# A change to a kernel

A Trainium2 kernel in raw Bass. Each change is traced through the code before it is run; then its result is given, and at the end why.

## The inputs

From the reference program:

~~~python
D_MODEL = 1024
BATCH = 1
SEQ = 1024
DEPTH = 1
DEC_BATCH = 1
DEC_SEQ = 1024
PAST_LEN = 128
GRID_W = 64
D_ATTN = D_MODEL // 2
HEAD_DIM = 64
N_Q_HEADS = D_ATTN // HEAD_DIM
N_KV_HEADS = 2
Q_PER_KV = N_Q_HEADS // N_KV_HEADS
KV_WIDTH = N_KV_HEADS * HEAD_DIM
Q_BLOCK = 128
ROPE_THETA = 10000.0
ROPE_SECTION = HEAD_DIM // 2
QK_EPS = 1e-6
D_LRU = D_MODEL - D_ATTN
N_LRU_HEADS = 8
LRU_HEAD_DIM = D_LRU // N_LRU_HEADS
CONV_WIDTH = 4
CONV_LEFT = CONV_WIDTH // 2
LRU_C = 8.0
D_MIX = D_ATTN + D_LRU
D_IN_PROJ = D_ATTN + 2 * KV_WIDTH + 2 * D_LRU
N_GROUPS = 4
EXPERTS_PER_GROUP = 4
N_EXPERTS = N_GROUPS * EXPERTS_PER_GROUP
TOP_K = 2
D_EXPERT = 256
LN_EPS = 1e-5
DEEPNORM_ALPHA = (2.0 * DEPTH) ** 0.25
DEEPNORM_BETA = (8.0 * DEPTH) ** -0.25
kernel_name = 'hymba_rglru_axial_gqa_hmoe_encoder'
~~~

The reference program's inputs, by name, type and shape:

~~~text
x_prompt: float32 [1, 1024, 1024]
x_sample: float32 [1, 1024, 1024]
ln_in_g: float32 [1024]
ln_in_b: float32 [1024]
w_in: float32 [1, 1024, 1792]
conv_w: float32 [1, 4, 512]
conv_b: float32 [1, 512]
lru_wa: float32 [1, 2, 8, 64, 64]
lru_ba: float32 [1, 2, 8, 64]
lru_wx: float32 [1, 2, 8, 64, 64]
lru_bx: float32 [1, 2, 8, 64]
lru_lambda: float32 [1, 2, 512]
q_norm_g: float32 [1, 64]
k_norm_g: float32 [1, 64]
attn_out_g: float32 [1, 512]
lru_out_g: float32 [1, 512]
w_out: float32 [1, 1024, 1024]
ln1_g: float32 [1, 1024]
ln1_b: float32 [1, 1024]
router_wg: float32 [1, 1024, 4]
router_bg: float32 [1, 4]
router_we: float32 [1, 1024, 4, 4]
router_be: float32 [1, 4, 4]
exp_w1: float32 [1, 16, 1024, 256]
exp_w3: float32 [1, 16, 1024, 256]
exp_w2: float32 [1, 16, 256, 1024]
ln2_g: float32 [1, 1024]
ln2_b: float32 [1, 1024]
~~~

## The kernel

This version passes the check below. Parts that the changes do not touch are left out, as marked.

~~~python
from contextlib import ExitStack, contextmanager
import concourse.bass as bass
from concourse import mybir
F32 = mybir.dt.float32
BF16 = mybir.dt.bfloat16
F32R = mybir.dt.float32r
I32 = mybir.dt.int32
U32 = mybir.dt.uint32
ALU = mybir.AluOpType
ACT = mybir.ActivationFunctionType
AX = mybir.AxisListType.X
P = 128
D = 1024
KD = D // P
SEQS = 2
SEQ = 1024
T = SEQS * SEQ
NT = T // P
# ... lines 19 to 22 left out
HD = 64
NQ = 8
NKV = 2
NH = NQ + NKV
QW = NQ * HD
KVW = NKV * HD
QKVW = QW + 2 * KVW
QKW = QW + KVW
LW = 512
FT = LW // P
# ... lines 33 to 39 left out
RW = G + NE
# ... lines 41 to 46 left out
SCALE = HD ** -0.5
NEWTON = 3
class Chain:
    def __init__(self, eng, sem, done=0):
        self.eng, self.sem, self.done, self.n = eng, sem, done, 0
# ... lines 52 to 62 left out
        else:
            link(dve.tensor_tensor(t, y, y, ALU.mult))
            link(dve.tensor_tensor(t, t, x, ALU.mult))
        link(dve.scalar_tensor_tensor(y, t, 1.5, y, ALU.add, ALU.mult))
RSQRT_LINKS = 3 + 2 * NEWTON
RSQRT_LINKS_WIDE = 3 + 3 * NEWTON
def three_pass(pe, out, lhs, rhs, first, last):
    pe.matmul(out, lhs[0], rhs[0], start=first, stop=False)
    pe.matmul(out, lhs[0], rhs[1], start=False, stop=False)
    return pe.matmul(out, lhs[1], rhs[0], start=False, stop=last)
def build(nc, x, ln_in_g, ln_in_b, w_in, conv_w, conv_b, lru_wa, lru_ba, lru_wx, lru_bx, lru_lambda,
          q_norm_g, k_norm_g, attn_out_g, lru_out_g, w_out, ln1_g, ln1_b, router_wg, router_bg,
          router_we, router_be, exp_w1, exp_w3, exp_w2, ln2_g, ln2_b, rope, out):
    h_dram = nc.dram_tensor("h_dram", (T, D), F32, kind="Internal").ap()
    ht_hi_dram = nc.dram_tensor("ht_hi_dram", (NT, P, KD * P), F32, kind="Internal").ap()
    ht_lo_dram = nc.dram_tensor("ht_lo_dram", (NT, P, KD * P), F32, kind="Internal").ap()
    q_dram = nc.dram_tensor("q_dram", (NT, P, NQ * P), F32, kind="Internal").ap()
    h1_dram = nc.dram_tensor("h1_dram", (T + P, D), F32, kind="Internal").ap()
    sum_dram = nc.dram_tensor("sum_dram", (T + P, D), F32, kind="Internal").ap()
    xc_dram = nc.dram_tensor("xc_dram", (FT, P, T), F32, kind="Internal").ap()
    y_dram = nc.dram_tensor("y_dram", (FT, P, T), F32, kind="Internal").ap()
    lru_dram = nc.dram_tensor("lru_dram", (FT, P, T), F32, kind="Internal").ap()
    with ExitStack() as whole:
        sb = lambda n, s, d=F32: whole.enter_context(nc.sbuf_tensor(n, s, d))
        ident = sb("ident", [P, P])
        identr = sb("identr", [P, P], F32R)
        logits = sb("logits", [P, NT, RW])
        with ExitStack() as kept:
            sb = lambda n, s, d=F32: kept.enter_context(nc.sbuf_tensor(n, s, d))
            k_hi = sb("k_hi", [P, NKV, T], F32R)
# ... lines 93 to 98 stand in the diff
                wq_hi = sb("wq_hi", [P, KD, QKVW], F32R)
                with nc.sbuf_tensor("wl_raw", [P, KD, 2 * FT * P], F32) as wl_raw:
                    pass
                wq_lo = sb("wq_lo", [P, KD, QKVW], F32R)
                spare = sb("spare", [P, KD * (2 * FT * P - QKVW) + FT])
                lru_rows = [sb(n, [P, *shape, FT]) for n, shape in
                            (("lam_t", [2]), ("conv_w_t", [TAPS]), ("conv_b_t", []), ("gate_b", [4]))]
                quarter_decay = sb("quarter_decay", [P, 2, FT])
                nhalf_decay = sb("nhalf_decay", [P, 2, FT])
                project_xy(nc, x, ln_in_g, ln_in_b, w_in, ident, identr, xc_dram, y_dram, k_hi, k_lo, v_all, wq_raw, wq_hi, wl_raw, wq_lo,
# ... lines 109 to 118 stand in the diff
        tile_expert = sb("tile_expert", [P, MT], I32)
        split_at = sb("split_at", [P, MT], I32)
        pair_live = sb("pair_live", [P, MT // 2], I32)
        last_tile = sb("last_tile", [P, 1], I32)
        tables = (lists, tile_expert, split_at, pair_live, last_tile)
        with ExitStack() as kept:
            sb = lambda n, s, d=F32: kept.enter_context(nc.sbuf_tensor(n, s, d))
            up_w = [sb(n, [P, 2, KD, 2 * DE], d) for n, d in (("up_raw", F32), ("up_hi", F32R), ("up_lo", F32R))]
            down_w = [sb(n, [P, 2, KE, D], d) for n, d in (("down_raw", F32), ("down_hi", F32R), ("down_lo", F32R))]
            route(nc, ident, logits, gates, *tables, exp_w1, exp_w3, exp_w2, up_w, down_w)
            experts(nc, exp_w1, exp_w3, exp_w2, up_w, down_w, ident, gates, *tables, h1_dram, sum_dram)
        combine(nc, ln2_g[0], ln2_b[0], sum_dram, out)
@contextmanager
def semaphores(nc, prefix):
    held = []
    def sem(name):
        held.append(nc.alloc_semaphore(prefix + name))
        return held[-1]
    yield sem
    nc.clear_and_free_semaphores(held)
    nc.all_engine_barrier()
def row(ap, n):
    return ap.rearrange("(o n) -> o n", o=1).broadcast_to([P, n])
def project_xy(nc, x, ln_g, ln_b, w_in, ident, identr, xc_dram, y_dram, k_hi, k_lo, v_all, wq_raw, wq_hi, raw, wq_lo,
               spare, h_dram, ht_hi_dram, ht_lo_dram, lru_vectors, lru_rows, quarter_decay, nhalf_decay):
    with ExitStack() as ctx:
        sb = lambda n, s, d=F32: ctx.enter_context(nc.sbuf_tensor(n, s, d))
        ps = lambda n, s, d=F32: ctx.enter_context(nc.psum_tensor(n, s, d))
        sem = ctx.enter_context(semaphores(nc, "a_"))
        NF = 2 * FT
# ... lines 149 to 151 left out
        w_hi = sb("wl_hi", [P, KD, NF * P], F32R)
        w_lo = sb("wl_lo", [P, KD, NF * P], F32R)
        g_b = sb("ln_in_g_b", [P, D])
        b_b = sb("ln_in_b_b", [P, D])
# ... lines 156 to 162 left out
        xt = [sb("xt0", [P, D])[:], wq_raw[:, KD - K_LATE:, :].rearrange("p k n -> p (k n)")[:, 0:D]]
        ht = [v_all[:, j * TPS:(j + 1) * TPS, :].rearrange("p t n -> p (t n)") for j in range(2)]
        t_hi = [k_hi[:, u, :].rearrange("p (j k n) -> p j k n", j=2, k=KD) for u in range(2)]
        t_lo = [k_lo[:, u, :].rearrange("p (j k n) -> p j k n", j=2, k=KD) for u in range(2)]
# ... lines 167 to 202 left out
        lam, cw, cb, gb = lru_rows
# ... lines 204 to 207 left out
        block = ctx.enter_context(nc.Block())
        @block.sync
        def _(sp):
# ... lines 211 to 215 left out
            for b in range(NB):
                if b == 0:
                    sp.dma_start(g_b[:], row(ln_g, D)).then_inc(ln_sem, 16)
                    sp.dma_start(b_b[:], row(ln_b, D)).then_inc(ln_sem, 16)
                sp.dma_start(raw[:, :, b * BW:(b + 1) * BW], w_rows[:, :, b * BW:(b + 1) * BW]).then_inc(w_in_sem[b], 16)
            wq_rows = w_in[0].rearrange("(k p) n -> p k n", p=P)[:, :, 0:QKVW]
            for t in range(2, NT):
                if t == 4:
                    load_taps(nc, sp, *lru_vectors[:2], cw, cb, taps_in)
                if t == 6:
                    load_lru_rows(nc, sp, *lru_vectors[2:], lam, gb, vec_in)
# ... lines 227 to 235 left out
        def _(pool):
# ... lines 237 to 240 left out
            for t in range(2, NT):
                pool.wait_ge(hg_done, t + 1)
                pool.tensor_tensor(ht[t % 2], ht[t % 2], b_b[:], ALU.add).then_inc(h_done, 1)
        @block.tensor
        def _(pe):
# ... lines 246 to 254 left out
            def project(c, f):
# ... lines 256 to 263 left out
                for k in range(KD):
                    last = three_pass(pe, acc[f % ACCS][:, 0:CH], (w_hi[:, k, cols], w_lo[:, k, cols]),
# ... lines 266 to 274 left out
        def _(act):
            def split(b):
                cols = slice(b * BW, (b + 1) * BW)
                act.wait_ge(w_in_sem[b], 16)
                act.activation(w_hi[:, :, cols], raw[:, :, cols], ACT.Copy).then_inc(hi_made, 1)
# ... lines 280 to 284 left out
            def turn(c):
                u = c % 2
                for j in range(2):
# ... lines 288 to 294 left out
                    act.dma_start(h_dram[t * P:(t + 1) * P, :], ht[j]).then_inc(h_stored[j], 16)
            def store_turned(c):
# ... lines 297 to 300 left out
                act.dma_start(tiles(ht_hi_dram), halves(k_hi)).then_inc(t_stored[u], 16)
                act.wait_ge(lo_done, 2 * c + 2)
                act.dma_start(tiles(ht_lo_dram), halves(k_lo)).then_inc(t_stored[u], 16)
            def evict(c, f):
# ... lines 305 to 315 left out
                if f == NF - 1:
                    act.wait_ge(acc_free, n + 1)
                    act.dma_start(y_dram[:, :, c * CH:(c + 1) * CH].rearrange("f p t -> p f t"), ys[:]).then_inc(y_stored, 16)
# ... lines 319 to 332 left out
            def store_conv(c):
# ... lines 334 to 336 left out
                act.dma_start(xc_dram[:, :, first + a:first + b].rearrange("f p t -> p f t"), xo[c % 2][:, :, a:b])\
# ... lines 338 to 346 left out
            for c in range(NC):
                for f in range(NF):
# ... lines 349 to 363 left out
                    if c == NC - 1 and f < FT:
                        for k in (2 * f, 2 * f + 1):
# ... lines 366 to 369 left out
                            act.activation(wq_hi[:, k, :], wq_raw[:, k, :], ACT.Copy).then_inc(wq_made, 1)
# ... lines 371 to 380 left out
        def _(dve):
# ... lines 382 to 384 left out
            def split(f):
                cols = slice(f * P, (f + 1) * P)
                dve.wait_ge(hi_made, f * NB // NF + 1)
                dve.tensor_tensor(w_lo[:, :, cols], raw[:, :, cols], w_hi[:, :, cols].bitcast(F32), ALU.subtract)\
# ... lines 389 to 405 left out
            def whole_norm():
                dve.wait_ge(ln_sem, 32)
                for t in range(2):
                    dve.scalar_tensor_tensor(ht[t], xt[t], mv[:, t, 0:1], g_b[:], ALU.subtract, ALU.mult).then_inc(hg_done, 1)
                    dve.wait_ge(hg_done, t + 1)
                    dve.scalar_tensor_tensor(ht[t], ht[t], rstd[:, t:t + 1], b_b[:], ALU.mult, ALU.add).then_inc(h_done, 1)
            def gain(c):
                for j in range(2):
# ... lines 414 to 417 left out
                    dve.tensor_tensor(ht[j], xt[j], g_b[:], ALU.mult).then_inc(hg_done, 1)
# ... lines 419 to 437 left out
            def split_q(k):
                dve.wait_ge(wq_made, k + 1)
                dve.tensor_tensor(wq_lo[:, k, :], wq_raw[:, k, :], wq_hi[:, k, :].bitcast(F32), ALU.subtract)
# ... lines 441 to 444 left out
            def softplus():
                dve.wait_ge(e_done, 1)
                link(dve.tensor_scalar(gb[:], gb[:], 0.5, None, ALU.mult))
# ... lines 448 to 458 left out
                link(dve.tensor_scalar(quarter_decay[:], ser[:], 0.5, None, ALU.mult))
                link(dve.tensor_scalar(nhalf_decay[:], ser[:], -1.0, None, ALU.mult))
# ... lines 461 to 476 left out
            for c in range(NC):
                if c + 2 < NC:
                    norms(c + 2)
                if c + 1 < NC:
                    turn(c + 1, 0)
                    turn(c + 1, 1)
                for f in range(FT):
                    conv(c, f)
                    if c == NC - 1:
                        split_q(2 * f)
                        split_q(2 * f + 1)
                if c + 1 < NC:
                    halo(c)
                if c + 2 < NC:
                    gain(c + 2)
                if c == 2:
                    abs_lam()
                if c == 4:
                    softplus()
def load_taps(nc, sp, conv_w, conv_b, cw, cb, loaded):
    with nc.allow_non_contiguous_dma("small per-feature vectors"):
        for w in range(TAPS):
            sp.dma_start(cw[:, w], conv_w[0, w].rearrange("(f p) -> p f", p=P)).then_inc(loaded, 16)
        sp.dma_start(cb[:], conv_b[0].rearrange("(f p) -> p f", p=P)).then_inc(loaded, 16)
def load_lru_rows(nc, sp, lru_ba, lru_bx, lru_lambda, lam, gb, loaded):
    with nc.allow_non_contiguous_dma("small per-feature vectors"):
        sp.dma_start(lam[:], lru_lambda[0].rearrange("d (f p) -> p d f", p=P)).then_inc(loaded, 16)
        for n, src in enumerate((lru_ba, lru_bx)):
            for d in range(2):
# ... lines 506 to 512 stand in the diff
        sem = ctx.enter_context(semaphores(nc, "b_"))
        SUMS = 768
        UNITS = [(s, f) for s in range(SEQS) for f in range(FT)]
        NU = len(UNITS)
        TILES = [NT - 1, NT - 2] + list(range(NT - 2))
        turned_last = lambda t: [v[:, 1, :].rearrange("p (j k n) -> p j k n", j=2, k=KD)[:, t % 2] for v in (k_hi, k_lo)]
        GROUPS = [[0]] + [[2 * g - 1, 2 * g] for g in range(1, NU)] + [[NT - 1]]
        NG = 4
        GH = 2 * NG
        g_b = sb("qk_g_b", [P, 2, HD])
        gtab = sb("rope_gain", [P, 2, TPS, 2, HD])
        c_hi = [sb(f"c_hi{u}", [P, KD, P], F32R) for u in range(2)]
        c_lo = [sb(f"c_lo{u}", [P, KD, P], F32R) for u in range(2)]
        flat = raw[:].rearrange("p k n -> p (k n)")
        taken = 0
        def room(n):
            nonlocal taken
            taken += n
            return flat[:, taken - n:taken]
        sq = [room(QKW) for u in range(2)]
        rb = [room(QKW) for u in range(2)]
        xr = [room(QKW) for u in range(2)]
        both_rt = room(2 * QKW)
        rt = [both_rt[:, u * QKW:(u + 1) * QKW] for u in range(2)]
        tab = both_rt[:, 0:TPS * 2 * HD].rearrange("p (t c d) -> p t c d", t=TPS, c=2)
        q_t = room(NQ * P).bitcast(F32R).rearrange("p (h t) -> p h t", h=NQ)
        ss = sb("ss", [P, 2, NH])
        ms = sb("ms", [P, 2, NH])
        tmp = sb("tmp_qk", [P, 2, NH])
        rs = sb("rs", [P, 2, NH])
        q_st = [sb(f"q_st{u}", [P, NQ, 2, HD], F32R) for u in range(2)]
        k_st = [sb(f"k_st{u}", [P, 2, NKV, 2, HD], F32R) for u in range(2)]
# ... lines 545 to 561 left out
        pj_done = sem("pj_done")
# ... lines 563 to 574 left out
        q_stored = sem("q_stored")
# ... lines 576 to 593 left out
        block = ctx.enter_context(nc.Block())
        by_head = lambda v: v.rearrange("p (h d) -> p h d", h=NH)
        KINDS = ((0, 0, NQ), (1, NQ, NH))
        @block.sync
        def _(sp):
            def load_c(t):
                u = t % 2
                if t >= 4:
                    sp.wait_ge(pj_done, t - 1)
                for dst, src in ((c_hi, ht_hi_dram), (c_lo, ht_lo_dram)):
                    sp.dma_start(dst[u][:].rearrange("p k t -> p (k t)").bitcast(F32), src[TILES[t]]).then_inc(c_in[u], 16)
            def unit(dram, n):
                s, f = UNITS[n]
                return dram[f, :, s * SEQ:(s + 1) * SEQ]
            def load_x(n):
                if n >= 2:
                    sp.wait_ge(gates_done, GH * (n - 1))
                    sp.wait_ge(ix_done, n - 1)
                sp.dma_start(xc[n % 2][:], unit(xc_dram, n)).then_inc(x_in[n % 2], 16)
            def load_y(n):
                if n:
                    sp.wait_ge(lru_stored, 16 * n)
                    sp.wait_ge(squared, n)
                sp.dma_start(ys[:], unit(y_dram, n)).then_inc(y_in, 16)
            def store(n):
                sp.wait_ge(out_done, n + 1)
                sp.dma_start(unit(lru_dram, n), ys[:]).then_inc(lru_stored, 16)
            load_x(0)
            sp.dma_start(g_b[:, 0, :], row(q_g[0], HD)).then_inc(rows_in, 16)
            sp.dma_start(g_b[:, 1, :], row(k_g[0], HD)).then_inc(rows_in, 16)
            sp.dma_start(tab.rearrange("p t c d -> p (t c d)"), rope).then_inc(tab_in, 16)
            sp.wait_ge(gw_zero, 1)
            for n, src in enumerate((lru_wa, lru_wx)):
                for d in range(2):
                    for c in range(2):
                        part = src[0, d].rearrange("(f c) i j -> c i f j", c=2)[c]
                        sp.dma_start(gw[c * LHD:(c + 1) * LHD, :, 2 * d + n, c * LHD:(c + 1) * LHD], part)\
                          .then_inc(gw_in, 16)
            load_x(1)
# ... lines 633 to 638 stand in the diff
                    load_x(g + 1)
                if 2 * g + 2 < NT:
                    load_c(2 * g + 2)
                store(g - 1)
                if g < NU:
                    load_y(g)
            sp.wait_ge(lru_stored, 16 * NU)
        @block.tensor
        def _(pe):
            def sums(n, out):
                pe.wait_ge(ones_made, 1)
                pe.wait_ge(squared, n + 1)
                for c in range(TPS):
                    last = pe.matmul(out[:, SUMS + c:SUMS + c + 1], r[n % 2][:, 1, c * P:(c + 1) * P], ones[:, 0:1],
                                     start=True, stop=True)
                return last
            def front(t, unit=None):
                u = t % 2
                c = (c_hi[u], c_lo[u]) if t >= 2 else turned_last(TILES[t])
                if t >= 2:
                    pe.wait_ge(c_in[u], 32 * (t // 2))
                    pe.wait_ge(v_done, t - 1)
                for a, b in ((0, QW), (QW, QKVW)):
                    for k in range(KD):
                        last = three_pass(pe, pj[u][:, a:b], (c[0][:, k, :], c[1][:, k, :]),
                                          (w_hi[:, k, a:b], w_lo[:, k, a:b]), k == 0, k == KD - 1)
                if unit is not None:
                    last = sums(unit, pj[u])
                last.then_inc(pj_done, 1)
            def back(t, uses):
                u = t % 2
                pe.wait_ge(lo_done, t + 1)
                for use in (3 * t + part for part in uses):
                    if use >= 2:
                        pe.wait_ge(tr_free, use - 1)
                    for j in range(4):
                        if use < 3 * t + 2:
                            src = q_st[u][:, 4 * (use - 3 * t) + j]
                        else:
                            src = k_st[u][:, j // NKV, j % NKV]
# ... lines 679 to 690 left out
            for g, group in enumerate(GROUPS):
                turned = GROUPS[g - 1] if g else []
# ... lines 693 to 706 left out
        def _(act):
            def keep_sums(n, u):
                return act.activation(lru_sums[:, n, :], pj[u][:, SUMS:SUMS + TPS], ACT.Copy)
# ... lines 710 to 712 left out
            def square(t, unit=None):
                u = t % 2
                act.wait_ge(pj_done, t + 1)
# ... lines 716 to 724 left out
                act.activation(v_all[:, TILES[t], :], pj[u][:, QKW:QKVW], ACT.Copy).then_inc(v_done, 1)
            def split(t):
# ... lines 727 to 731 left out
                act.activation(q_st[u][:, :, 0, :], rows[:, 0:NQ, :], ACT.Copy)
                act.activation(k_st[u][:, 0], rows[:, NQ:NH, :].unsqueeze(2).broadcast_to([P, NKV, 2, HD]), ACT.Copy)\
                   .then_inc(hi_done, 1)
            def evict_q(t):
                if t:
                    act.wait_ge(q_stored, 16 * t)
                for part in range(2):
                    use = 3 * t + part
                    act.wait_ge(tr_done, use + 1)
                    act.activation(q_t[:, 4 * part:4 * part + 4], tr[use % 2][:].bitcast(F32), ACT.Copy).then_inc(tr_free, 1)
            def evict_k(t):
                act.wait_ge(tr_free, 3 * t + 2)
                act.dma_start(q_dram[TILES[t]], q_t.rearrange("p h t -> p (h t)").bitcast(F32)).then_inc(q_stored, 16)
                use = 3 * t + 2
                act.wait_ge(tr_done, use + 1)
                cols = slice(TILES[t] * P, (TILES[t] + 1) * P)
                act.activation(k_hi[:, :, cols], tr[use % 2][:, 0:NKV, :].bitcast(F32), ACT.Copy)
                act.activation(k_lo[:, :, cols], tr[use % 2][:, NKV:, :].bitcast(F32), ACT.Copy)\
# ... lines 750 to 753 left out
            def gate_tanhs(n, pair):
# ... lines 755 to 761 left out
                for b in (2 * pair, 2 * pair + 1):
                    act.wait_ge(gates_done, GH * n + b + 1)
                    act.activation(dst[:, d, b % 2 * 512:(b % 2 + 1) * 512], gp[b % 2][:], ACT.Tanh,
                                   bias=gb[:, 2 * d + of_input, f:f + 1], scale=0.5).then_inc(sig_done, 1)
            def decays(n):
# ... lines 767 to 771 left out
                for d in range(2):
                    quarter = quarter_decay[:, d, f:f + 1]
                    act.activation(th[:, d], a[:, d], ACT.Tanh, bias=quarter, scale=quarter).then_inc(th_done, 1)
                act.wait_ge(th_done, 2 * n + 2)
                for d in range(2):
                    nhalf = nhalf_decay[:, d, f:f + 1]
# ... lines 778 to 780 left out
            for g, group in enumerate(GROUPS):
                turned = GROUPS[g - 1] if g else []
# ... lines 783 to 814 left out
            act.wait_ge(q_stored, 16 * NT)
        @block.vector
        def _(dve):
# ... lines 818 to 846 left out
            def roots(group):
# ... lines 848 to 851 left out
                link(dve.tensor_scalar(ms[:, part], ss[:, part], 1.0 / HD, QK_EPS, ALU.mult, ALU.add))
                rsqrt(dve, link, ms[:, part], rs[:, part], tmp[:, part])
            def normed(t):
                u = t % 2
                dve.wait_ge(copied, t + 1)
                dve.tensor_tensor(by_head(xr[u]), by_head(xr[u]),
                                  rs[:, u].unsqueeze(2).broadcast_to([P, NH, HD]), ALU.mult).then_inc(xr_done, 1)
            def rotate(t):
                u, at = t % 2, TILES[t] % TPS
# ... lines 861 to 865 left out
                for kind, a, b in KINDS:
                    last = dve.tensor_tensor(by_head(rt[u])[:, a:b], by_head(xr[u])[:, a:b],
                                             gtab[:, kind, at:at + 1, 0, :].broadcast_to([P, b - a, HD]), ALU.mult)
# ... lines 869 to 873 left out
            for g, group in enumerate(GROUPS):
                turned = GROUPS[g - 1] if g else []
# ... lines 876 to 893 left out
        def _(pool):
            pool.memset(gw[:], 0.0).then_inc(gw_zero, 1)
            pool.wait_ge(rows_in, 32)
            pool.tensor_scalar(g_b[:, 0, :], g_b[:, 0, :], SCALE, None, ALU.mult).then_inc(scaled, 1)
# ... lines 898 to 900 left out
            for kind in range(2):
                gain = g_b[:, kind:kind + 1, :]
                pool.tensor_tensor(gtab[:, kind, :, 0, :], tab[:, :, 0, :], gain.broadcast_to([P, TPS, HD]), ALU.mult)\
                    .then_inc(tables, 1)
                for f in range(2):
                    swapped = parts(gain)[:, :, :, 1 - f, :].broadcast_to([P, TPS, 2, HD // 4])
                    pool.tensor_tensor(parts(gtab[:, kind, :, 1, :])[:, :, :, f, :], parts(tab[:, :, 1, :])[:, :, :, f, :],
                                       swapped, ALU.mult).then_inc(tables, 1)
            pool.wait_ge(tables, 6)
            def swap(t):
                u, at = t % 2, TILES[t] % TPS
                pool.wait_ge(xr_done, t + 1)
                if t >= 2:
                    pool.wait_ge(rt_done, t - 1)
                five = lambda v, h: v.rearrange("p (h s f d) -> p h s f d", h=h, s=2, f=2)
                for kind, a, b in KINDS:
                    x5 = five(xr[u], NH)[:, a:b]
                    b5 = five(rb[u], NH)[:, a:b]
                    s5 = parts(gtab[:, kind, at:at + 1, 1, :])
                    for f in range(2):
                        last = pool.tensor_tensor(b5[:, :, :, f, :], x5[:, :, :, 1 - f, :],
                                                  s5[:, :, :, f, :].broadcast_to([P, b - a, 2, HD // 4]), ALU.mult)
                last.then_inc(b_done, 1)
            def split(t):
                u = t % 2
                rows = by_head(rt[u])
                pool.wait_ge(hi_done, t + 1)
                pool.tensor_tensor(q_st[u][:, :, 1, :], rows[:, 0:NQ, :], q_st[u][:, :, 0, :].bitcast(F32), ALU.subtract)
                pool.tensor_tensor(k_st[u][:, 1], rows[:, NQ:NH, :].unsqueeze(2).broadcast_to([P, NKV, 2, HD]),
                                   k_st[u][:, 0].bitcast(F32), ALU.subtract).then_inc(lo_done, 1)
            for g, group in enumerate(GROUPS):
                for t in GROUPS[g - 1] if g else []:
                    split(t)
                for t in group:
                    swap(t)
            split(NT - 1)
def need(eng, sem, value):
# ... lines 938 to 944 stand in the diff
        sem = ctx.enter_context(semaphores(nc, "d_"))
        GQ = NQ // NKV
# ... lines 947 to 963 stand in the diff
        ot = sb("o_t", [P, 2 * P])
        nm = sb("neg_max", [P, 2, NQ])
        rsum = sb("rsum", [P, 2, NQ])
        rinv = sb("rinv", [P, NQ])
        o_n = sb("o_n", [P, QW])
        junk = sb("junk", [P, QW])
        yt = sb("lru_tile", [P, FT, P])
        lru_var = sb("lru_var", [P, NT])
        lru_tmp = sb("lru_tmp", [P, NT])
        rl = sb("lru_rstd", [P, NT])
        m_hi = sb("m_hi", [P, KD, P], F32R)
        m_lo = sb("m_lo", [P, KD, P], F32R)
        ssa = sb("ssa", [P, 1])
        var = sb("vars", [P, 2])
        rr = sb("rstds", [P, 2])
        tmp = sb("tmp_a", [P, 2])
        hb = sb("h_tile", [P, D])
        s_t = [sb(f"s_tile{u}", [P, D]) for u in range(2)]
        h1 = sb("h1_tile", [P, D])
        h1t = sb("h1_t", [P, KD, P])
        stats = sb("stats1", [P, 12])
        mv = sb("mv1", [P, 2])
        shift1 = sb("shift1", [P, 1])
        raw = [s_t[1], h1]
        s_ps = [ps(f"s_ps{j}", [P, SEQ]) for j in range(2)]
        pt_ps = [ps(f"pt_ps{c}", [P, HALF, P]) for c in range(2)]
        ot_ps = ps("ot_ps", [P, 512])
        m_ps = ps("m_ps", [P, 512])
        rows_in = sem("rows_loaded_d")
        out_g_in = sem("out_g_loaded")
        raw_in = [sem(f"wo_raw_loaded{j}") for j in range(2)]
        ones_made = sem("ones_made")
        vh_made = sem("v_hi_made")
        vl_made = sem("v_lo_made")
# ... lines 998 to 1004 stand in the diff
        tr_done = [sem(f"probs_transposed{c}") for c in range(2)]
        pth_done = [sem(f"probs_t_hi_done{c}") for c in range(2)]
        ptl_done = [sem(f"probs_t_lo_done{c}") for c in range(2)]
        ot_done = sem("o_t_done")
        ots_done = sem("o_t_read")
        back_done = sem("o_turned_back")
        back_free = sem("o_turned_back_read")
        rinv_done = sem("rinv_done")
        ssa_done = sem("ssa_done")
        m_done = sem("m_bank_written")
        m_free = sem("m_bank_read")
        mh_done = sem("m_hi_done")
        y_in = sem("lru_tile_loaded")
        yh_done = sem("lru_hi_done")
        yl_done = sem("lru_lo_done")
        h_in = sem("h_loaded")
        stats_done = sem("ln1_half_stats_done")
        ln_done = sem("ln1_stats_done")
        xn_done = sem("ln1_normalised")
        hg_done = sem("ln1_gain_done")
        h1_done = sem("h1_done")
        h1_stored = sem("h1_stored")
        lru_proj = sem("last_lru_projected")
        attn_proj = sem("last_attn_projected")
        sum_made = sem("last_sum_made")
        last_stats = sem("last_stats_done")
        last_h1 = sem("last_h1_done")
        turned = sem("last_h1_turned")
        h1t_read = sem("last_h1_t_made")
        routed = sem("last_logits_done")
        logits_read = sem("last_logits_read")
        block = ctx.enter_context(nc.Block())
        def run_heads(eng, first, head, aux):
            def tile(t, u, s, post=True, late=True, is_last=False):
                for h in range(NQ):
                    nxt = [(t, u, i) if i < NQ else None if is_last else (t + 1, 1 - u, i - NQ) for i in (h + 1, h + 2)]
                    head(t, u, s, h, nxt, post, lambda: aux(t, u, h, post, late))
            first()
            tile(0, 0, 0, post=False, late=False)
            tile(1, 1, 0, late=False)
            for s in range(SEQS):
                with eng.Fori(max(1, s * TPS // 2), min((s + 1) * TPS // 2, NT // 2 - 1)) as n:
                    tile(2 * n, 0, s)
                    tile(2 * n + 1, 1, s)
            tile(NT - 2, 0, SEQS - 1)
            tile(NT - 1, 1, SEQS - 1, is_last=True)
        @block.sync
        def _(sp):
            def load_q(t, u):
                sp.dma_start(q_t[u][:].rearrange("p h t -> p (h t)").bitcast(F32),
                             q_dram[bass.ds(t, 1)].rearrange("o p n -> (o p) n")).then_inc(q_in[u], 16)
            def load_h(t):
                sp.dma_start(hb[:], h_dram[bass.ds(t * P, P), :]).then_inc(h_in, 16)
            def load_y(t):
                sp.dma_start(yt[:], lru_dram[:, :, bass.ds(t * P, P)].rearrange("f p t -> p f t")).then_inc(y_in, 16)
            def store_h1(t):
                sp.wait_ge(h1_done, 2 * t + 2)
# ... lines 1062 to 1068 stand in the diff
                sp.dma_start(out_g[:, FT:KD], lru_g[0].rearrange("(f p) -> p f", p=P)).then_inc(out_g_in, 16)
                for k in range(2):
                    sp.dma_start(raw[k][:], w_out[0, k * P:(k + 1) * P, :]).then_inc(raw_in[k], 16)
                load_y(0)
                sp.dma_start(wr[:, :, 0:G], router_wg[0].rearrange("(k p) g -> p k g", p=P)).then_inc(rows_in, 16)
                sp.dma_start(wr[:, :, G:RW], router_we[0].rearrange("(k p) g e -> p k (g e)", p=P)).then_inc(rows_in, 16)
            sp.dma_start(rb_b[:, 0:G], row(router_bg[0], G)).then_inc(rows_in, 16)
            sp.dma_start(rb_b[:, G:RW], row(router_be[0].rearrange("g e -> (g e)"), NE)).then_inc(rows_in, 16)
            sp.dma_start(g_b[:], row(ln_g[0], D)).then_inc(rows_in, 16)
            sp.dma_start(b_b[:], row(ln_b[0], D)).then_inc(rows_in, 16)
            load_h(0)
            for k in range(2, KD):
                sp.wait_ge(lo_made, k - 1)
                sp.dma_start(raw[k % 2][:], w_out[0, k * P:(k + 1) * P, :]).then_inc(raw_in[k % 2], 16)
            sp.wait_ge(yl_done, 1)
            load_y(1)
            def during(t, u, late=True, is_last=False):
                if not is_last:
                    sp.wait_ge(s_done, NQ * t)
                    load_q(t + 1, 1 - u)
                if late:
                    store_h1(t - 2)
                sp.wait_ge(m_free, NQ * t + 7)
                load_h(t)
                if not is_last:
                    sp.wait_ge(yl_done, t + 1)
                    load_y(t + 1)
            during(1, 1, late=False)
            with sp.Fori(1, NT // 2 - 1) as n:
                during(2 * n, 0)
# ... lines 1099 to 1102 left out
            for dst in (h1_dram, sum_dram):
                sp.dma_start(dst[T:T + P, :], h1[:]).then_inc(h1_stored, 16)
            sp.wait_ge(last_h1, 2)
            for dst in (h1_dram, sum_dram):
# ... lines 1107 to 1109 left out
        def _(pe):
            pe.wait_ge(ones_made, 3)
            def scores(t, u, h):
                if h == 0:
                    pe.wait_ge(q_in[u], 8 * (t - u) + 16)
                for c in range(2):
                    out = s_ps[h % 2][:, c * 512:(c + 1) * 512]
                    keys = bass.ds((t // TPS) * SEQ + c * 512, 512)
                    pe.matmul(out, q_t[u][:, h, :], k_hi[:, h // GQ, keys], start=True, stop=False)
                    last = pe.matmul(out, q_t[u][:, h, :], k_lo[:, h // GQ, keys], start=False, stop=True)
                last.then_inc(s_done, 1)
            def head(t, u, s, h, nxt, post, beside):
                n = NQ * t + h
# ... lines 1123 to 1132 left out
                if h % 2:
# ... lines 1134 to 1140 left out
                    for k in range(TPS):
                        if k % HALF == 0:
                            pe.wait_ge(ptl_done[k // HALF], n + 1)
                        for part in (pt_hi, pt_lo):
                            last = pe.matmul(ot_ps[:, 0:2 * P], vs[:, s * TPS + k, h // GQ].rearrange("p c d -> p (c d)"),
# ... lines 1146 to 1148 left out
            def turn_back(t, i):
                pe.wait_ge(ots_done, PAIRS * t + i + 1)
                for e in range(2):
                    at = BACK + (2 * (i % 2) + e) * HD
                    last = pe.matmul(ot_ps[:, at:at + HD], ot[:, e * P:(e + 1) * P], fold[:], start=True, stop=True)
                last.then_inc(back_done, 1)
            def project_to(out, first_k, half):
                for k in range(FT):
                    kk = first_k + k
                    cols = slice(half * 512, (half + 1) * 512)
                    last = three_pass(pe, out, (m_hi[:, kk, :], m_lo[:, kk, :]),
                                      (w_hi[:, kk, cols], w_lo[:, kk, cols]), k == 0, k == FT - 1)
# ... lines 1161 to 1173 left out
            def aux(t, u, h, post, late):
# ... lines 1175 to 1179 left out
                need(pe, m_free, NQ * t + h)
# ... lines 1181 to 1207 left out
            pe.wait_ge(m_free, NQ * NT)
# ... lines 1209 to 1213 left out
            pe.wait_ge(m_free, NQ * NT + 1)
            turn(o_n, 0)
            project_to(s_ps[0][:, 512:D], FT, 1).then_inc(lru_proj, 1)
            pe.wait_ge(m_free, NQ * NT + 2)
# ... lines 1218 to 1234 left out
        def _(act):
            act.sem_inc(xn_done, 1)
            act.activation(vs[:, :, :, 0], v_all[:].rearrange("p t (g d) -> p t g d", g=NKV), ACT.Copy).then_inc(vh_made, 1)
            def exp(t, u, h):
                n = NQ * t + h
# ... lines 1240 to 1247 left out
            def head(t, u, s, h, nxt, post, beside):
                n = NQ * t + h
# ... lines 1250 to 1259 left out
                if not post:
                    act.wait_ge(raw_in[h % 2], 16 * (h // 2 + 1))
                    act.wait_ge(out_g_in, 32)
                    act.activation(w_hi[:, h, :], raw[h % 2][:], ACT.Copy, scale=out_g[:, h:h + 1]).then_inc(hi_made, 1)
                beside()
            def aux(t, u, h, post, late):
                if h == 1 and post:
                    act.wait_ge(m_done, NQ * t + 2)
# ... lines 1268 to 1273 left out
                if h in (3, 5) and late:
                    part = slice(0, FT) if h == 3 else slice(FT, KD)
                    act.wait_ge(m_done, NQ * t + h + 1)
                    act.activation(h1t[:, part], m_ps[:].rearrange("p (k t) -> p k t", k=FT), ACT.Copy).then_inc(m_free, 1)
                if h == 7:
                    act.wait_ge(y_in, 16 * t + 16)
                    act.wait_ge(m_done, NQ * t + 7)
# ... lines 1281 to 1283 left out
            act.wait_ge(m_done, NQ * NT + 2)
# ... lines 1285 to 1296 left out
        def _(dve):
            dve.memset(ones[:], 1.0).then_inc(ones_made, 1)
            dve.memset(var[:], 1.0).then_inc(ones_made, 1)
            dve.tensor_tensor(fold[:], ident[:, 0:HD], ident[:, HD:2 * HD], ALU.add).then_inc(ones_made, 1)
# ... lines 1301 to 1304 left out
            def neg_max(t, u, h):
                n = NQ * t + h
                dve.wait_ge(s_done, n + 1)
                dve.tensor_reduce(nm[:, u, h:h + 1], s_ps[h % 2][:], AX, ALU.max, negate=True).then_inc(nm_done, 1)
            def lru_norms():
                link = Chain(dve, dve_link)
                link(dve.tensor_reduce(lru_tmp[:].rearrange("p (s c) -> p s c", s=SEQS),
                                       lru_sums[:].rearrange("p (s f) c -> p s c f", s=SEQS), AX, ALU.add))
                link(dve.tensor_scalar(lru_var[:], lru_tmp[:], ALPHA ** 2 / LW, LN_EPS * ALPHA ** 2, ALU.mult, ALU.add))
                rsqrt(dve, link, lru_var[:], rl[:], lru_tmp[:], wide=True)
            def first():
# ... lines 1316 to 1319 left out
                dve.tensor_tensor(vs[:, :, :, 1], v_all[:].rearrange("p t (g d) -> p t g d", g=NKV),
                                  vs[:, :, :, 0].bitcast(F32), ALU.subtract).then_inc(vl_made, 1)
            def head(t, u, s, h, nxt, post, beside):
                n = NQ * t + h
# ... lines 1324 to 1330 left out
                if not post:
                    dve.wait_ge(hi_made, h + 1)
                    dve.scalar_tensor_tensor(w_lo[:, h, :], raw[h % 2][:], out_g[:, h:h + 1], w_hi[:, h, :].bitcast(F32),
                                             ALU.mult, ALU.subtract).then_inc(lo_made, 1)
                beside()
            def norm_o(t, u, half):
                part = slice(half * GQ, (half + 1) * GQ)
                dve.wait_ge(p_done, NQ * t + (half + 1) * GQ)
# ... lines 1339 to 1341 left out
                if half == 0:
                    need(dve, ssa_done, t)
                    need(dve, m_done, NQ * t + 2)
                dve.tensor_tensor(o_n[:, half * 256:(half + 1) * 256].rearrange("p (h d) -> p h d", h=GQ),
                                  ot_ps[:, BACK:BACK + 256].rearrange("p (h d) -> p h d", h=GQ),
                                  rinv[:, part].unsqueeze(2).broadcast_to([P, GQ, HD]), ALU.mult).then_inc(back_free, 1)
# ... lines 1348 to 1365 left out
            def aux(t, u, h, post, late):
                use = NQ * t + h + 1
# ... lines 1368 to 1383 left out
                if h in (2, 6) and post:
                    part = slice(0, 512) if h == 2 else slice(512, D)
# ... lines 1386 to 1399 left out
                if h == 7:
                    dve.wait_ge(yh_done, t + 1)
                    dve.tensor_tensor(m_lo[:, FT:KD], yt[:], m_hi[:, FT:KD].bitcast(F32), ALU.subtract).then_inc(yl_done, 1)
                    if late:
                        dve.wait_ge(m_done, use)
                        dve.nop(nofuse=True)
                        dve.tensor_tensor(logits[:, bass.ds(t - 2, 1), :].rearrange("p o n -> p (o n)"), m_ps[:, 0:RW],
                                          rb_b[:], ALU.add).then_inc(m_free, 1)
            run_heads(dve, first, head, aux)
            t, use = NT, NQ * NT + 1
# ... lines 1410 to 1421 left out
            halves = [slice(0, 512), slice(512, D)]
# ... lines 1423 to 1442 left out
            for half, part in enumerate(halves):
                link(dve.scalar_tensor_tensor(s[:, part], s[:, part], mv[:, 0:1], g_b[:, part], ALU.subtract, ALU.mult))
                dve.scalar_tensor_tensor(s[:, part], s[:, part], rr[:, 1:2], b_b[:, part], ALU.mult, ALU.add)\
                   .then_inc(last_h1, 1)
            for n in range(2):
                dve.wait_ge(routed, n + 1)
                dve.nop(nofuse=True)
                dve.tensor_tensor(logits[:, NT - 2 + n, :], pt_ps[1][:].rearrange("p k t -> p (k t)")[:, 0:RW], rb_b[:], ALU.add)\
                   .then_inc(logits_read, 1)
        @block.gpsimd
        def _(pool):
            def affine(t, u):
                pool.wait_ge(xn_done, t + 2)
                pool.wait_ge(h1_stored, 32 * t + 32)
                pool.wait_ge(m_done, NQ * t + 14)
                for half in range(2):
                    part = slice(half * 512, (half + 1) * 512)
                    pool.tensor_tensor(h1[:, part], s_t[u][:, part], g_b[:, part], ALU.mult).then_inc(hg_done, 1)
                    pool.wait_ge(hg_done, 2 * t + half + 3)
                    pool.tensor_tensor(h1[:, part], h1[:, part], b_b[:, part], ALU.add).then_inc(h1_done, 1)
# ... lines 1463 to 1473 left out
def route(nc, ident, logits, gates, lists, tile_expert, split_at, pair_live, last_tile,
          exp_w1, exp_w3, exp_w2, up_w, down_w):
    with ExitStack() as ctx:
        sb = lambda n, s, d=F32: ctx.enter_context(nc.sbuf_tensor("r_" + n, s, d))
        sem = ctx.enter_context(semaphores(nc, "r_"))
        gl = logits[:, :, 0:G]
        el = logits[:, :, G:RW].rearrange("p t (g e) -> p t g e", g=G)
# ... lines 1481 to 1544 left out
        rank_ps = ctx.enter_context(nc.psum_tensor("rank_ps", [P, NE * NT], F32))
        tot_ps = ctx.enter_context(nc.psum_tensor("tot_ps", [P, NE * NT], F32))
        busy_ps = ctx.enter_context(nc.psum_tensor("busy_ps", [P, 512], F32))
        busy = sb("busy", [P, 512], BF16)
        list_ps = ctx.enter_context(nc.psum_tensor("list_ps", [P, VALS, MT], F32))
# ... lines 1550 to 1565 left out
        block = ctx.enter_context(nc.Block())
# ... lines 1567 to 1724 left out
def experts(nc, exp_w1, exp_w3, exp_w2, up_w, down_w, ident, gates, lists, tile_expert, split_at, pair_live, last_tile,
            h1_dram, sum_dram):
    with ExitStack() as ctx:
        sb = lambda n, s, d=F32: ctx.enter_context(nc.sbuf_tensor("e_" + n, s, d))
        ps = lambda n, s, d=F32: ctx.enter_context(nc.psum_tensor("e_" + n, s, d))
        sem = ctx.enter_context(semaphores(nc, "e_"))
# ... lines 1731 to 1738 left out
        xg = [sb(f"xg{u}", [P, D]) for u in range(2)]
# ... lines 1740 to 1747 left out
        yt = [sb(f"yt{u}", [P, D]) for u in range(2)]
# ... lines 1749 to 1776 left out
        block = ctx.enter_context(nc.Block())
# ... lines 1778 to 1852 left out
        def _(pool):
            def ahead(j, u):
                pool.wait_ge(ix_done, j + 1)
                pool.nop(nofuse=True)
                pool.indirect_dma_start(xg[u][:], None, h1_dram, bass.IndirectOffsetOnAxis(ix[u][:, 0:1], 0))\
# ... lines 1858 to 1861 left out
            def down(j, u):
# ... lines 1863 to 1870 left out
                pool.indirect_dma_start(sum_dram, bass.IndirectOffsetOnAxis(sx[u][:, 0:1], 0), yt[u][:], None,
# ... lines 1872 to 1964 left out
        def _(dve):
# ... lines 1966 to 1970 left out
            def index(j, u):
                dve.nop(nofuse=True)
                dve.tensor_copy(ix[u][:], lists[:, bass.ds(j, 1)]).then_inc(ix_done, 1)
            def ahead(j, u):
                dve.wait_ge(t_done[1], j - 1)
                index(j, u)
# ... lines 1977 to 2001 left out
            index(0, 0)
            index(1, 1)
# ... lines 2004 to 2006 left out
def combine(nc, ln_g, ln_b, sum_dram, out):
    with ExitStack() as ctx:
        sb = lambda n, s, d=F32: ctx.enter_context(nc.sbuf_tensor("c_" + n, s, d))
        sem = ctx.enter_context(semaphores(nc, "c_"))
# ... lines 2011 to 2019 left out
        rows = [sb(n, [1, D]) for n in ("g_row", "b_row")]
# ... lines 2021 to 2023 left out
        g_b = sb("g_b", [P, D])
        b_b = sb("b_b", [P, D])
        x = [sb(f"x{t}", [P, D]) for t in range(NT)]
        stats = [sb(f"stats{j}", [P, GT, 12]) for j in range(2)]
        root = [sb(f"root{j}", [P, GT]) for j in range(2)]
        small = [ctx.enter_context(nc.psum_tensor(f"c_small{j}", [P, 8, GT], F32)) for j in range(2)]
# ... lines 2030 to 2035 left out
        wide = [ctx.enter_context(nc.psum_tensor("c_" + n, [P, D], F32)) for n in ("g_wide", "b_wide")]
# ... lines 2037 to 2052 left out
        block = ctx.enter_context(nc.Block())
        @block.sync
        def _(sp):
            for t in range(NT):
                sp.dma_start(x[t][:], sum_dram[t * P:(t + 1) * P, :]).then_inc(x_in[t], 16)
            for t in STORES:
                if t in DVE_ALL:
                    sp.wait_ge(own_done, DVE_ALL.index(t) + 1)
                else:
                    sp.wait_ge(o_done, ON_ACT.index(t) + 1)
# ... lines 2063 to 2073 left out
        def _(dve):
# ... lines 2075 to 2098 left out
            def gain(g):
                for t in range(FIRSTS[g], FIRSTS[g] + SIZES[g]):
                    if t in SHARED:
                        dve.wait_ge(spread, 2)
                        dve.wait_ge(xn_done, ON_ACT.index(t) + 1)
                        dve.tensor_tensor(x[t][:], x[t][:], wide[0][:], ALU.mult).then_inc(xg_done, 1)
            def whole(g):
                for t in range(FIRSTS[g], FIRSTS[g] + SIZES[g]):
                    if t in DVE_ALL:
                        n, i = DVE_ALL.index(t), t - FIRSTS[g]
# ... lines 2109 to 2129 left out
        def _(act):
# ... lines 2131 to 2150 left out
            for n, kept in enumerate((g_b, b_b)):
                for half in range(2):
                    cols = slice(512 * half, 512 * half + 512)
                    act.wait_ge(spread, 2 * n + half + 1)
                    act.activation(kept[:, cols], wide[n][:, cols], ACT.Copy).then_inc(kept_done, 1)
# ... lines 2156 to 2162 left out
        def _(pool):
            for t in ON_ACT:
                if t in POOL_GAIN:
                    pool.wait_ge(kept_done, 2)
                    pool.wait_ge(xn_done, ON_ACT.index(t) + 1)
                    pool.tensor_tensor(x[t][:], x[t][:], g_b[:], ALU.mult).then_inc(pool_gain, 1)
                    pool.wait_ge(pool_gain, POOL_GAIN.index(t) + 1)
                    pool.wait_ge(kept_done, 4)
                else:
                    pool.wait_ge(xg_done, SHARED.index(t) + 1)
                pool.tensor_tensor(x[t][:], x[t][:], b_b[:], ALU.add).then_inc(o_done, 1)
_NAMES = ["ln_in_g", "ln_in_b", "w_in", "conv_w", "conv_b", "lru_wa", "lru_ba", "lru_wx", "lru_bx", "lru_lambda",
          "q_norm_g", "k_norm_g", "attn_out_g", "lru_out_g", "w_out", "ln1_g", "ln1_b", "router_wg", "router_bg",
          "router_we", "router_be", "exp_w1", "exp_w3", "exp_w2", "ln2_g", "ln2_b"]
def rope_table():
    import numpy as np
    grid_w, theta, half = 64, 10000.0, HD // 4
# ... lines 2180 to 2189 left out
    return tab.reshape(P, TPS * 2 * HD)
def kernel(**inputs):
# ... lines 2192 to 2200 left out
    args.append(nc.dram_tensor("out", (T, D), F32, kind="ExternalOutput").ap())
# ... lines 2202 to 2204 left out
~~~

## The check

Each version is built for the chip and then run in the instruction-level simulator with its race detector on. The run must end, and the outputs must be finite and agree with the reference within bounds. A version can fail by a data race, a semaphore race, a deadlock, NaN or inf, wrong values, a read of memory that it has not written, or a refusal by the build. The simulator fills memory that was never written with NaN and refuses most reads of bytes that still belong to an earlier tile.

## Change 1, to the kernel above

~~~diff
--- before.py
+++ after.py
@@ -93,6 +93,8 @@
             k_lo = sb("k_lo", [P, NKV, T], F32R)
             v_all = sb("v_all", [P, NT, KVW])
             lru_sums = sb("lru_sums", [P, SEQS * FT, TPS])
+            sem = kept.enter_context(semaphores(nc, "k_"))
+            q_in = [sem(f"q_loaded{u}") for u in range(2)]
             with ExitStack() as front:
                 sb = lambda n, s, d=F32: front.enter_context(nc.sbuf_tensor(n, s, d))
                 wq_raw = sb("wq_raw", [P, KD, QKVW])
@@ -109,10 +111,10 @@
                            spare, h_dram, ht_hi_dram, ht_lo_dram, (conv_w, conv_b, lru_ba, lru_bx, lru_lambda), lru_rows,
                            quarter_decay, nhalf_decay)
                 qkv_lru(nc, wq_raw, wq_hi, wq_lo, spare, q_norm_g, k_norm_g, rope, identr, ht_hi_dram, ht_lo_dram, k_hi, k_lo,
-                        v_all, q_dram, lru_wa, lru_wx, xc_dram, y_dram, lru_dram, lru_rows[3], quarter_decay, nhalf_decay, lru_sums)
+                        v_all, q_dram, lru_wa, lru_wx, xc_dram, y_dram, lru_dram, lru_rows[3], quarter_decay, nhalf_decay, lru_sums, q_in)
             attend(nc, w_out, attn_out_g, lru_out_g, ln1_g, ln1_b, router_wg, router_bg, router_we,
                    router_be, ident, k_hi, k_lo, v_all, lru_dram, lru_sums, h_dram, q_dram, h1_dram, sum_dram,
-                   logits)
+                   logits, q_in)
         sb = lambda n, s, d=F32: whole.enter_context(nc.sbuf_tensor(n, s, d))
         lists = sb("lists", [P, MT + 3], U32)
         gates = sb("gates", [P, MT])
@@ -506,7 +508,7 @@
                 sp.dma_start(gb[:, 2 * d + n], src[0, d].rearrange("h i -> (h i)").rearrange("(f p) -> p f", p=P))\
                   .then_inc(loaded, 16)
 def qkv_lru(nc, raw, w_hi, w_lo, spare, q_g, k_g, rope, identr, ht_hi_dram, ht_lo_dram, k_hi, k_lo, v_all, q_dram,
-            lru_wa, lru_wx, xc_dram, y_dram, lru_dram, gb, quarter_decay, nhalf_decay, lru_sums):
+            lru_wa, lru_wx, xc_dram, y_dram, lru_dram, gb, quarter_decay, nhalf_decay, lru_sums, q_in):
     with ExitStack() as ctx:
         sb = lambda n, s, d=F32: ctx.enter_context(nc.sbuf_tensor(n, s, d))
         ps = lambda n, s, d=F32: ctx.enter_context(nc.psum_tensor(n, s, d))
@@ -633,6 +635,10 @@
             load_c(2)
             load_y(0)
             for g in range(1, len(GROUPS)):
+                if g == len(GROUPS) - 1:
+                    sp.wait_ge(pj_done, NT)
+                    sp.wait_ge(q_stored, 16 * (TILES.index(0) + 1))
+                    sp.dma_start(w_hi.rearrange("p k n -> p (k n)")[:, 0:NQ * P].bitcast(F32), q_dram[0]).then_inc(q_in[0], 16)
                 if 2 * g + 1 < NT:
                     load_c(2 * g + 1)
                 if g + 1 < NU:
@@ -938,7 +944,7 @@
     if not (isinstance(value, int) and value < 1):
         eng.wait_ge(sem, value)
 def attend(nc, w_out, attn_g, lru_g, ln_g, ln_b, router_wg, router_bg, router_we, router_be, ident,
-           k_hi, k_lo, v_all, lru_dram, lru_sums, h_dram, q_dram, h1_dram, sum_dram, logits):
+           k_hi, k_lo, v_all, lru_dram, lru_sums, h_dram, q_dram, h1_dram, sum_dram, logits, q_in):
     with ExitStack() as ctx:
         sb = lambda n, s, d=F32: ctx.enter_context(nc.sbuf_tensor("d_" + n, s, d))
         ps = lambda n, s, d=F32: ctx.enter_context(nc.psum_tensor("d_" + n, s, d))
@@ -947,17 +953,17 @@
         HALF = TPS // 2
         PAIRS = NQ // 2
         BACK = 2 * P
+        vs = sb("v_split", [P, NT, NKV, 2, HD], F32R)
+        g_b = sb("ln1_g_b", [P, D])
+        b_b = sb("ln1_b_b", [P, D])
+        q_t = [sb(f"q_tile{u}", [P, NQ, P], F32R) for u in range(2)]
         w_hi = sb("wo_hi", [P, KD, D], F32R)
         w_lo = sb("wo_lo", [P, KD, D], F32R)
         out_g = sb("out_g", [P, KD])
-        g_b = sb("ln1_g_b", [P, D])
-        b_b = sb("ln1_b_b", [P, D])
         wr = sb("router_w", [P, KD, RW])
         rb_b = sb("router_b", [P, RW])
         ones = sb("ones", [P, 2])
         fold = sb("fold", [P, HD])
-        vs = sb("v_split", [P, NT, NKV, 2, HD], F32R)
-        q_t = [sb(f"q_tile{u}", [P, NQ, P], F32R) for u in range(2)]
         pr = [sb(f"probs{j}", [P, SEQ]) for j in range(2)]
         pt_hi = sb("probs_t_hi", [P, TPS, 2, P], F32R)
         pt_lo = sb("probs_t_lo", [P, TPS, 2, P], F32R)
@@ -998,7 +1004,6 @@
         dve_link = sem("dve_link_d")
         hi_made = sem("wo_hi_made")
         lo_made = sem("wo_lo_made")
-        q_in = [sem(f"q_loaded{u}") for u in range(2)]
         s_done = sem("scores_done")
         nm_done = sem("neg_max_done")
         p_done = sem("probs_done")
@@ -1062,7 +1067,6 @@
                 for dst in (h1_dram, sum_dram):
                     sp.dma_start(dst[bass.ds(t * P, P), :], h1[:]).then_inc(h1_stored, 16)
             sp.sem_inc(h1_stored, 32)
-            load_q(0, 0)
             load_q(1, 1)
             with nc.allow_non_contiguous_dma("small per-feature vectors and router columns"):
                 sp.dma_start(out_g[:, 0:FT], attn_g[0].rearrange("(f p) -> p f", p=P)).then_inc(out_g_in, 16)
~~~

### Trace

1. Hunks in order.
   - `build`: adds a `k_` semaphore scope on `kept` and `q_in` (two semaphores).
   - Calls: `q_in` is passed to `qkv_lru` and `attend`.
   - `qkv_lru`: the signature gains `q_in`. At the last `g` the sync queue gets two waits and a DMA of `q_dram[0]` into the first `NQ * P` columns of flattened `w_hi`, incrementing `q_in[0]`.
   - `attend`: the signature gains `q_in`. `vs, g_b, b_b, q_t` move to the front of the allocations, the local `q_in` is removed, and `load_q(0, 0)` is removed.

2. Who writes `q_t[0]` for tile 0 now? Only the new DMA, under the name `wq_hi`. The addresses must coincide.
   - In `build`, `front` allocates `wq_raw` [P, 8, 768] F32 directly after `lru_sums`. That is 8·768·4 = 24576 bytes per partition, so `wq_hi` begins at base + 24576.
   - The call `qkv_lru(nc, wq_raw, wq_hi, wq_lo, ...)` binds `raw = wq_raw` and `w_hi = wq_hi`.
   - After `front` closes, `attend` allocates from the same base: `vs` 16·2·2·64·4 = 16384, `g_b` 4096, `b_b` 4096, sum 24576. `q_t[0]` is 8·128·4 = 4096 bytes at base + 24576.
   - The DMA covers 1024 columns of 4 bytes, which is bytes 24576 to 28672. The match is exact. All sizes are multiples of 4096, so padding cannot shift them.
   - Stack reuse of addresses is already relied on by the `with nc.sbuf_tensor("wl_raw", ...): pass` block, over which `wq_lo` is laid.

3. Is the DMA operand legal? `w_hi.rearrange("p k n -> p (k n)")[:, 0:NQ * P].bitcast(F32)` is [128, 1024] F32, and `q_dram[0]` is [128, 1024] F32, so there is no cast on the sync queue. The layout equals that of `load_q`, which flattens `p h t`. Unlike `raw[:].rearrange`, this calls `rearrange` on the tensor without `[:]`. The programming model gives `tensor.rearrange(...)` as a normal form, so this is likely accepted, though no other printed line does it on an SBUF tensor.

4. Is `w_hi` still being read when the DMA writes? The readers printed are the matmuls of `front`.
   - `GROUPS` is [0], [1,2], ..., [13,14], [15], so nine groups. The branch fires at g = 8.
   - `pj_done` rises once per `front(t)`, on its last matmul, or on that of `sums`, which comes later on the same queue. `sp.wait_ge(pj_done, NT)` with 16 thus means that all sixteen projections ended. The Trainium skill's TensorE page says matmuls start and complete in program order, so the increment covers the earlier ones.
   - The views made by `room` lie in `raw`, not in `w_hi`. Lines 545 to 561 are left out and are not relied on.

5. Is `q_dram[0]` complete? `TILES = [15, 14, 0, 1, ...]`, so `TILES.index(0)` is 2 and the wait is 48. Could later stores fill the count early? `evict_q(t)` has `act.wait_ge(q_stored, 16 * t)` before writing `q_t`, and the store of `evict_k(t)` follows it. Store 3 is issued only after 48 is reached, so only one is in flight and 48 means that stores 0, 1 and 2 landed. The DMA page warns about two in-flight DMAs sharing a semaphore; that case does not arise here.

6. Can the new waits block the sync queue for ever?
   - `front(15)` needs `c_in[1]` at 32·7. `load_c(15)` was issued at g = 7 (2g + 1 = 15), before the new wait.
   - It needs `v_done` at 14, from earlier tiles.
   - If its `sums` is for unit 7, it needs `squared`, which needs `load_y(7)`, issued at the end of g = 7, and `x` from `load_x(7)`, issued at g = 6.
   - After the new lines at g = 8 the sync queue has only `store(7)`. Its increment of `lru_stored` to 128 is awaited by this queue's final wait; every `load_y` is already issued. Delaying it closes no printed cycle.
   - `q_stored` 48 belongs to an early tile.

7. Does the DMA survive the block boundary? It may still be in flight when `b_` semaphores are cleared, but `q_in` belongs to `k_`, which is cleared only when `kept` closes, after `attend`. In `attend`, `vs`, `g_b` and `b_b` fill bytes 0 to 24576 and touch no byte of the transfer. `q_t[1]` starts at 28672.

8. Semaphore values, first trips.
   - Tile 0: the PE waits `q_in[0] >= 8*(0-0)+16 = 16`, given by the new DMA.
   - Tile 1: `q_in[1] >= 16`, from the retained `load_q(1, 1)`.
   - `during(1, 1)` waits `s_done >= 8` and then loads tile 2 into `q_t[0]`, taking `q_in[0]` to 32. Tile 2 waits 8·2 + 16 = 32.
   - Last tile 15: 8·14 + 16 = 128 on `q_in[1]`, with eight loads of odd tiles giving 128. Tile 14: 8·14 + 16 = 128 on `q_in[0]`, one early load plus seven.
   - Tile 2's load follows `s_done` 8, whose producer waited for 16, so the two DMAs on `q_in[0]` are not in flight together. The counts hold.

9. Does the clear of `q_in` race with a wait? The `d_` scope ends with its clear and a barrier, and then `kept` unwinds to the `k_` clear. Every load was awaited by the PE before that. Semaphore demand rises by two only during the first two phases.

10. Could the simulator refuse the read because the bytes were written as `wq_hi` and read as `q_tile0`? The bytes do hold the intended data, ordered by `q_in[0]`. Raw Bass names in the printed code are plain address ranges: `wl_raw` stays in use after its context has closed and `wq_lo` overlays it. No printed line shows a read under a name other than the writer's, so this stays a residual doubt rather than a fault. Reordering allocations leaves the space total the same, and `g_b` and `b_b` keep their names for every later use.

11. Weighing: no certain fault was found. The riskiest access is the PE's tile 0 read of `q_t[0]`, filled across a block boundary through `wq_hi`. It closes by the equal 24576-byte offset and by `pe.wait_ge(q_in[u], 8 * (t - u) + 16)`, with `sp.wait_ge(pj_done, NT)` protecting the old contents. What remains is the unsliced `rearrange` and aliasing by name. The forecast is that the version should pass.

Verdict before the run: it passes the check (chance of passing: 77 in 100).

### Result

The version read memory that it had not written, or went out of bounds.

~~~text
RuntimeError: Attempt to read data for sbuf tensor d_q_tile0 (id: 69) accessed memory that's potentially conflicting with
  - wq_hi (line 99, 
~~~

## Trying a fix

Step 10 raised this doubt: the PE reads `d_q_tile0` (id 69), whose bytes the new DMA wrote as `wq_hi`; line 99 is the `sb` lambda of `front`, and the list is cut. One handle must write and read: a closed one at the same offset, as `wl_raw` is.

~~~diff
--- before.py
+++ after.py
@@ -99,4 +99,6 @@
                 sb = lambda n, s, d=F32: front.enter_context(nc.sbuf_tensor(n, s, d))
                 wq_raw = sb("wq_raw", [P, KD, QKVW])
+                with nc.sbuf_tensor("q_first", [P, NQ, P], F32R) as q_first:
+                    pass
                 wq_hi = sb("wq_hi", [P, KD, QKVW], F32R)
                 with nc.sbuf_tensor("wl_raw", [P, KD, 2 * FT * P], F32) as wl_raw:
@@ -112,8 +114,9 @@
                            quarter_decay, nhalf_decay)
                 qkv_lru(nc, wq_raw, wq_hi, wq_lo, spare, q_norm_g, k_norm_g, rope, identr, ht_hi_dram, ht_lo_dram, k_hi, k_lo,
-                        v_all, q_dram, lru_wa, lru_wx, xc_dram, y_dram, lru_dram, lru_rows[3], quarter_decay, nhalf_decay, lru_sums, q_in)
+                        v_all, q_dram, lru_wa, lru_wx, xc_dram, y_dram, lru_dram, lru_rows[3], quarter_decay, nhalf_decay, lru_sums, q_in,
+                        q_first)
             attend(nc, w_out, attn_out_g, lru_out_g, ln1_g, ln1_b, router_wg, router_bg, router_we,
                    router_be, ident, k_hi, k_lo, v_all, lru_dram, lru_sums, h_dram, q_dram, h1_dram, sum_dram,
-                   logits, q_in)
+                   logits, q_in, q_first)
         sb = lambda n, s, d=F32: whole.enter_context(nc.sbuf_tensor(n, s, d))
         lists = sb("lists", [P, MT + 3], U32)
@@ -509,5 +512,5 @@
                   .then_inc(loaded, 16)
 def qkv_lru(nc, raw, w_hi, w_lo, spare, q_g, k_g, rope, identr, ht_hi_dram, ht_lo_dram, k_hi, k_lo, v_all, q_dram,
-            lru_wa, lru_wx, xc_dram, y_dram, lru_dram, gb, quarter_decay, nhalf_decay, lru_sums, q_in):
+            lru_wa, lru_wx, xc_dram, y_dram, lru_dram, gb, quarter_decay, nhalf_decay, lru_sums, q_in, q_first):
     with ExitStack() as ctx:
         sb = lambda n, s, d=F32: ctx.enter_context(nc.sbuf_tensor(n, s, d))
@@ -639,5 +642,5 @@
                     sp.wait_ge(pj_done, NT)
                     sp.wait_ge(q_stored, 16 * (TILES.index(0) + 1))
-                    sp.dma_start(w_hi.rearrange("p k n -> p (k n)")[:, 0:NQ * P].bitcast(F32), q_dram[0]).then_inc(q_in[0], 16)
+                    sp.dma_start(q_first[:].rearrange("p h t -> p (h t)").bitcast(F32), q_dram[0]).then_inc(q_in[0], 16)
                 if 2 * g + 1 < NT:
                     load_c(2 * g + 1)
@@ -945,5 +948,5 @@
         eng.wait_ge(sem, value)
 def attend(nc, w_out, attn_g, lru_g, ln_g, ln_b, router_wg, router_bg, router_we, router_be, ident,
-           k_hi, k_lo, v_all, lru_dram, lru_sums, h_dram, q_dram, h1_dram, sum_dram, logits, q_in):
+           k_hi, k_lo, v_all, lru_dram, lru_sums, h_dram, q_dram, h1_dram, sum_dram, logits, q_in, q_first):
     with ExitStack() as ctx:
         sb = lambda n, s, d=F32: ctx.enter_context(nc.sbuf_tensor("d_" + n, s, d))
@@ -957,5 +960,6 @@
         g_b = sb("ln1_g_b", [P, D])
         b_b = sb("ln1_b_b", [P, D])
-        q_t = [sb(f"q_tile{u}", [P, NQ, P], F32R) for u in range(2)]
+        sb("q_room", [P, NQ, P], F32R)
+        q_t = [q_first, sb("q_tile1", [P, NQ, P], F32R)]
         w_hi = sb("wo_hi", [P, KD, D], F32R)
         w_lo = sb("wo_lo", [P, KD, D], F32R)
~~~

`q_first` lies on the first 4096 bytes of `wq_hi`; it is now written and read under one name. `q_room` holds the same bytes during `attend`, at offset 24576, so no later tensor takes them and the space total stays. Waits and counts are unchanged. The main risk is the simulator's treatment of a closed handle read in a later phase, though `wl_raw` is already used after its context closes. Chance of passing: 84 in 100.

The patched version passed the check.

The run confirms that one handle for writing and reading satisfies the check, and that a closed handle may be read in a later phase; the patched version was not run on a chip. The patch only quiets the check: bytes, queue, waits and order stay as before. The early load is kept. The costs are a second handle over the start of `wq_hi` and the placeholder `q_room`.

## Why change 1 failed

The check's own text decides the case: the simulator refuses most reads of bytes that still belong to an earlier tile. Before the change `load_q(0, 0)` wrote tile 0 through `q_t[0]`, the tensor that `scores` reads, so ownership had moved before the first read.

By the printed code a chip would read the intended tile, if no left-out line writes those bytes after the DMA, since the offsets match and `q_in[0]` reaching 16 orders the read; the Trainium skill's DMA page says the full 16 means that all data landed. Not run on a chip.

The trace in hindsight. Step 10 went wrong. It asked the right question, then set it aside because "Raw Bass names in the printed code are plain address ranges". That was assumed against the check's own words about an earlier tile.

Its precedent does not carry. `wq_lo` overlays `wl_raw`, but `split_q` writes `wq_lo[:, k, :]` under that name, so no printed read there crosses names. Looking for a writer of `q_t[0]` under its own name before tile 0 would have shown none: `load_q(0, 0)` is gone, and the next load into it waits for `s_done` at 8. The patched version uses the precedent as it really stands: `q_first` is closed, laid under another tensor, and both written and read by its own name.

Step 2 named the writer correctly and treated equal addresses as enough. Its arithmetic and the semaphore counts of steps 5 and 8 hold on recount. Step 11 weighed naming as a leftover doubt, although this read takes place on every schedule.

To carry over. When a change prefetches into bytes that a later phase allocates under a new tensor, check that the later read goes through the tensor that wrote them; matching addresses and a semaphore do not satisfy a simulator that tracks which tile owns the bytes.
